# A change to a kernel

A Trainium2 kernel in raw Bass. Each change is traced through the code before it is run; then its result is given, and at the end why.

## The inputs

From the reference program:

~~~python
D_MODEL = 1024
BATCH = 1
SEQ = 1024
DEPTH = 1
DEC_BATCH = 1
DEC_SEQ = 64
PAST_LEN = 512
CHUNK = 64
N_META = 16
HEAD_DIM = 64
R_HEADS = 8
R_WIDTH = R_HEADS * HEAD_DIM
DECAY_LORA = 64
AAA_LORA = 64
GATE_LORA = 128
R_COLS = 3 * R_WIDTH + DECAY_LORA + AAA_LORA + GATE_LORA
LNX_EPS = 64e-5
A_HEADS = 8
A_KV_HEADS = 2
A_GROUP = A_HEADS // A_KV_HEADS
A_WIDTH = A_HEADS * HEAD_DIM
A_KV_WIDTH = A_KV_HEADS * HEAD_DIM
WINDOW = 128
WIN_CHUNKS = WINDOW // CHUNK
SCALE = HEAD_DIM ** -0.5
N_BUCKETS = 32
MAX_DISTANCE = 128
MIX_WIDTH = R_WIDTH + A_WIDTH
IN_COLS = R_COLS + A_WIDTH + 2 * A_KV_WIDTH
D_FF = 4 * D_MODEL
NORM_EPS = 1e-6
NEG = -1e30
kernel_name = 'hymba_rwkv7_swa_sink_stream_step'
~~~

The reference program's inputs, by name, type and shape:

~~~text
x_prompt: float32 [1, 1024, 1024]
x_sample: float32 [1, 64, 1024]
state_wkv: float32 [1, 1, 8, 64, 64]
state_shift: float32 [1, 1, 1, 1792]
cache_win_k: float32 [1, 1, 128, 2, 64]
cache_win_v: float32 [1, 1, 128, 2, 64]
cache_meta_k: float32 [1, 1, 16, 2, 64]
cache_meta_v: float32 [1, 1, 16, 2, 64]
meta_tokens: float32 [16, 1024]
rel_bias: float32 [32, 8]
norm1: float32 [1, 1024]
w_in: float32 [1, 1024, 2560]
mu_shift: float32 [1, 1792]
w0: float32 [1, 512]
w2: float32 [1, 64, 512]
a0: float32 [1, 512]
a2: float32 [1, 64, 512]
g2: float32 [1, 128, 512]
k_k: float32 [1, 512]
k_a: float32 [1, 512]
r_k: float32 [1, 8, 64]
lnx_w: float32 [1, 512]
lnx_b: float32 [1, 512]
q_norm: float32 [1, 64]
k_norm: float32 [1, 64]
attn_sink: float32 [1, 8]
attn_out_norm: float32 [1, 512]
w_out: float32 [1, 1024, 1024]
norm2: float32 [1, 1024]
w_up: float32 [1, 1024, 4096]
w_down: float32 [1, 4096, 1024]
~~~

## The kernel

This version passes the check below. Parts that the changes do not touch are left out, as marked.

~~~python
from contextlib import ExitStack
import numpy as np
import concourse.bass as bass
from concourse import mybir
F32 = mybir.dt.float32
F32R = mybir.dt.float32r
ALU = mybir.AluOpType
ACT = mybir.ActivationFunctionType
AX_X = mybir.AxisListType.X
P = 128
D_MODEL, SEQ, N_META, DEC_SEQ = 1024, 1024, 16, 64
HD = 64
PAD = 48
T = PAD + N_META + SEQ + DEC_SEQ
NT = T // P
S0 = T - DEC_SEQ
KT = D_MODEL // P
RT = 14
# ... lines 19 to 22 left out
KEPT = [(64, 320), (384, 384), (768, 384)]
# ... lines 24 to 31 left out
NROW = 78
class Count:
    def __init__(self, sem, per=1):
        self.sem, self.per = sem, per
    def n(self, step, k=0):
        return step * self.per + (k + 1)
def build_program(nc, i, o):
    with ExitStack() as whole:
        used = []
        def sem(name, per=1):
            used.append(nc.alloc_semaphore(name))
            return Count(used[-1], per)
# ... lines 44 to 47 left out
        def sb(name, shape, dt=F32, ctx=whole, side="left"):
            return ctx.enter_context(nc.sbuf_tensor(name, shape, dt, side=side))
# ... lines 50 to 52 left out
        par = sb("par", [P, NROW])
        eps = sb("eps", [P, 4])
        last_p = sb("last_p", [P, 2, RT])
        w_stage = sb("w_stage", [P, 2, KT, P])
        bank = [whole.enter_context(nc.psum_tensor(f"bank{b}", [P, 512], F32)) for b in range(8)]
        projected = whole.enter_context(ExitStack())
        proj = sb("proj", [P, NU, T], F32, projected)
        biased = whole.enter_context(ExitStack())
        bias = sb("bias", [P, 3, 4, 144], F32, biased, "right")
# ... lines 62 to 73 left out
        s = dict(sem=sem, sb=sb, proj=proj, ident=ident, ones=ones, ones_bd=ones_bd, par=par, eps=eps, last_p=last_p,
                 w_stage=w_stage, bank=bank, col=col, bias=bias, wa=wa,
# ... lines 76 to 85 left out
def three_pass(pe, out, hi, lo, x_hi, x_lo, first, last):
    pe.matmul(out, hi, x_hi, start=first, stop=False)
    pe.matmul(out, hi, x_lo, start=False, stop=False)
    return pe.matmul(out, lo, x_hi, start=False, stop=last)
def phase_project(nc, i, o, s):
    sem, sb, proj, ident, ones_bd, par, eps = (s[k] for k in "sem sb proj ident ones_bd par eps".split())
    w_stage, bank, col, last_p = (s[k] for k in "w_stage bank col last_p".split())
    with ExitStack() as ctx:
# ... lines 94 to 102 left out
        stat = sb("stat", [P, NT], F32, ctx)
        diff = sb("diff", [P, T], F32, ctx)
        nsq = diff[:].rearrange("p (g c) -> p g c", g=3)
# ... lines 106 to 108 left out
        NX = 4
        x_tok = [lent(b) for b in range(NX)]
        x_nrm = [lent(4 + b) for b in range(2)]
        x_scl = [lent(6 + b) for b in range(2)]
# ... lines 113 to 115 left out
        x_in = [sem(f"x_in{b}", 16) for b in range(NX)]
        b_in, bvec_t, bvec_c, bvec_out, toep = sem("bias_w_in"), sem("bvec_t"), sem("bvec_c"), sem("bvec_out"), sem("toep")
# ... lines 118 to 131 stand in the diff
        PAIR = (18, 19)
        ps, f = s["ps"], s["fills"]
        AR0, Bt, Kt, Z2, L2, enL, SQ, BB, KE = (s["prep"][n] for n in "AR0 Bt Kt Z2 L2 enL SQ BB KE".split())
        tiny, reset, wa, masks_in = s["tiny"], s["reset"], s["wa"], s["masks_in"]
        def in_pair(pos, g):
            return 3 * PAIR[0] + 2 * g + 1 + PAIR.index(pos)
# ... lines 138 to 144 left out
        with nc.Block() as block:
            @block.sync
            def _(sp):
# ... lines 148 to 184 left out
                for hl in range(2):
                    half = slice(64 * hl, 64 * hl + 64)
                    sp.dma_start(bias[half, 2, :, 16:144], toeplitz(hl, 79, -1, 128)).then_inc(toep.sem, 16)
                    for var, off, step in ((0, 127, -1), (1, 63, -1), (2, 0, 0)):
                        sp.dma_start(bias[half, var, :, 0:16], toeplitz(hl, off, step, 16)).then_inc(toep.sem, 16)
# ... lines 190 to 194 left out
            def _(pool):
                for v, e in enumerate((EPS, LNX_EPS, 1.0, -0.5)):
                    pool.memset(eps[:, v:v + 1], e)
                pool.memset(tiny[:], 1e-35).then_inc(pads.sem, 1)
# ... lines 199 to 205 stand in the diff
                pool.memset(bias[:, 0, :, 16:80], NEG).then_inc(pads.sem, 1)
                pool.wait_ge(toep.sem, 128)
                pool.tensor_copy(bias[:, 1, :, 16:144], bias[:, 2, :, 16:144])
                pool.tensor_copy(bias[:, 0, :, 80:144], bias[:, 2, :, 80:144])
                pool.wait_ge(ps["L_ok"].sem, ps["L_ok"].n(0))
                pool.tensor_tensor(L2[:, 512:1024], L2[:, 0:512], Z2[:, 0:512], ALU.subtract).then_inc(ps["lx_ok"].sem, 1)
            @block.scalar
            def _(act):
                def hi(pos, slot, w=None):
# ... lines 215 to 217 left out
                    act.activation(w_hi[slot][:], w_stage[:, slot], ACT.Copy).then_inc(whi_ok.sem, 1)
# ... lines 219 to 226 left out
                def head_squares(m):
                    for g, (c, n) in enumerate(GROUPS):
                        act.wait_ge(acc_read.sem, acc_read.n(m, g))
                        if m > 0:
                            act.wait_ge(nrm_ok.sem, nrm_ok.n(3 * m - 3 + g))
                        act.activation(nsq[:, g, 0:n], proj[:, 14 + m, c:c + n], ACT.Square).then_inc(sq_ok.sem, 1)
                def head_rstd(m):
# ... lines 234 to 241 stand in the diff
                    act.activation(x_part(0, t // 3)[:, :, P * (t % 3):P * (t % 3) + P], x_nrm[t % 2].rearrange("p (k c) -> p k c", k=KT),
# ... lines 243 to 245 left out
                for t in range(NT):
                    b = t % 2
# ... lines 248 to 259 stand in the diff
                        hi(t // 2 - 2, t // 2 - 2)
# ... lines 261 to 273 left out
                hi(7, 1)
                evac(6, 0, 13)
                hi(8, 0)
# ... lines 277 to 283 stand in the diff
                    act.wait_ge(low.sem, low.n(k + 1))
                    act.activation(v, v, ACT.Exp, scale=-1.0).then_inc(low.sem, 1)
                    k += 3
                with act.Fori(1, 5) as it:
                    hi(it * 2 + FIRST, 1, it * 16 + 96)
                    evac(it * 2 + (FIRST - 1), 0, it * 2 - 1)
# ... lines 290 to 334 left out
            def _(dve):
                gain = col("n1", 0, 8).unsqueeze(2)
                def x_gain(t):
                    dve.wait_ge(x_turned.sem, x_turned.n(t))
                    for h in range(2):
                        src = bank[4 + 2 * (t % 2) + h][:].rearrange("p (k c) -> p k c", k=4)
                        dve.tensor_tensor(x_nrm[t % 2].rearrange("p (k c) -> p k c", k=KT)[:, 4 * h:4 * h + 4], src,
                                          gain[:, 4 * h:4 * h + 4].to_broadcast([P, 4, P]), ALU.mult).then_inc(x_gained.sem, 1)
                def x_lower(t):
                    dve.wait_ge(xhi_ok.sem, xhi_ok.n(t))
                    at = slice(P * (t % 3), P * (t % 3) + P)
                    dve.tensor_tensor(x_part(1, t // 3)[:, :, at], x_nrm[t % 2].rearrange("p (k c) -> p k c", k=KT),
                                      x_part(0, t // 3)[:, :, at].bitcast(F32), ALU.subtract).then_inc(xlo_ok.sem, 1)
                    dve.wait_ge(xlo_ok.sem, xlo_ok.n(t))
                def lo(pos, slot):
# ... lines 350 to 352 left out
                    dve.tensor_tensor(w_lo[:, slot], w_stage[:, slot], w_hi[slot][:].bitcast(F32), ALU.subtract).then_inc(wlo_ok.sem, 1)
                def mix(pos, u):
                    dve.wait_ge(acc_read.sem, in_pair(pos, 2) if isinstance(pos, int) and pos in PAIR else acc_read.n(pos, 2))
# ... lines 356 to 371 stand in the diff
                for t in range(NT):
                    if t == 1:
                        dve.wait_ge(par_t.sem, par_t.n(0))
                        dve.tensor_copy(par[:], bank[3][:, 0:NROW]).then_inc(par_ok.sem, 1)
# ... lines 376 to 437 left out
            def _(pe):
# ... lines 439 to 446 left out
                def product(pos, slot, g, ks):
                    c, n = GROUPS[g]
                    at = slice(c - 384 * g, c - 384 * g + n)
                    for k in ks:
                        mm = three_pass(pe, bank[3 * slot + g][:, 0:n], w_hi[slot][:, k], w_lo[:, slot, k],
                                        x_part(0, g)[:, k, at], x_part(1, g)[:, k, at], k == 0, k == KT - 1)
                    return mm
                def unit(pos, slot):
                    pe.wait_ge(wlo_ok.sem, wlo_ok.n(pos))
                    for g in range(3):
                        if not isinstance(pos, int) or pos >= 2:
                            pe.wait_ge(acc_read.sem, acc_read.n(pos - 2, g))
                        product(pos, slot, g, range(KT)).then_inc(acc_full.sem, 1)
                def head_sums(m):
                    for g, (c, n) in enumerate(GROUPS):
# ... lines 462 to 468 stand in the diff
                    pe.sem_inc(f.read[b], 1)
# ... lines 470 to 483 left out
                product(0, 0, 0, range(4, 8)).then_inc(acc_full.sem, 1)
                turn(7)
                turn(8)
                for g in (1, 2):
                    pe.wait_ge(xlo_ok.sem, xlo_ok.n(3 * g + 2))
                    product(0, 0, g, range(KT)).then_inc(acc_full.sem, 1)
# ... lines 490 to 494 left out
                with pe.Fori(0, 5) as it:
                    for sl in range(2):
# ... lines 497 to 505 stand in the diff
                        ma = pe.matmul(bank[f.bank("za*")][:, c], wa[64:128, c], proj[64:128, 12, 0:P], start=True, stop=True)
# ... lines 507 to 512 left out
                for g in range(3):
                    for pos in PAIR:
# ... lines 515 to 517 left out
                        product(pos, pos % 2, g, range(KT)).then_inc(acc_full.sem, 1)
# ... lines 519 to 522 left out
def phase_heads(nc, i, o, s):
    sem, sb, proj, ident, ones_bd, par, eps = (s[k] for k in "sem sb proj ident ones_bd par eps".split())
    bank, col, w_stage = s["bank"], s["col"], s["w_stage"]
    with ExitStack() as ctx:
# ... lines 527 to 553 left out
        bias = s["bias"]
        v = locals()
    tile_heads(nc, s, v, Setup(i, o, s, v), OutProjection(i, s), i, o)
class Setup:
    def __init__(self, i, o, s, v):
        self.i, self.o, self.s, self.v = i, o, s, v
        sem = s["sem"]
# ... lines 561 to 624 left out
        for name, src in (("wk_s", "ck"), ("wv_s", "cv")):
            act.dma_start(o[name].rearrange("a b t k d -> (a b t) (k d)")[0:64], i[src][64:128]).then_inc(self.outs.sem, 16)
    def scalar(self, act):
        v, bank = self.v, self.s["bank"]
        act.wait_ge(self.kv_t.sem, self.kv_t.n(1))
        for b in range(2):
            dst = self.kvo[b]
# ... lines 632 to 636 left out
        v, bank = self.v, self.s["bank"]
# ... lines 638 to 640 left out
    def tensor(self, pe):
        bank, proj, ident, last_p = (self.s[k] for k in "bank proj ident last_p".split())
# ... lines 643 to 648 left out
        bank, ident = self.s["bank"], self.s["ident"]
# ... lines 650 to 665 left out
        self.index, count = {}, [1] * 8
# ... lines 667 to 695 left out
def tile_heads(nc, s, v, setup, outp, i, o):
    sem, proj, ident, ones_bd, eps, bank, col = (s[k] for k in "sem proj ident ones_bd eps bank col".split())
    tri, lvl, reset, id2, wa, g2, bias, rk_bd, centre, tiny = (
# ... lines 699 to 740 left out
    LAST = NT - 1
# ... lines 742 to 1587 left out
class OutProjection:
    def __init__(self, i, s):
        sem, sb, proj = (s[k] for k in "sem sb proj".split())
# ... lines 1591 to 1595 left out
            self.hT, self.xn = sb("hT", [P, KT, T], F32, ctx), sb("xn", [P, 2, 384], F32, ctx)
# ... lines 1597 to 1605 left out
        self.uwh, self.uwl = sem("up_w_hi", 2), sem("up_w_lo", 2)
# ... lines 1607 to 1642 left out
        proj, w_stage = self.s["proj"], self.s["w_stage"]
# ... lines 1644 to 1647 left out
        w, c, dst = self.i["w_out"], slice(P * m, P * m + P), self.stage(m)
        for rows, k, src in ((slice(0, P), slice(0, 4), w[0:512, c].rearrange("(k p) c -> p k c", p=P)),
                             (slice(0, 64), slice(4, 8), w[512:768, c].rearrange("(k p) c -> p k c", p=64)),
                             (slice(64, P), slice(4, 8), w[768:1024, c].rearrange("(k p) c -> p k c", p=64))):
# ... lines 1652 to 1672 left out
    def rstd(self, act, g, read=None):
        eps = self.s["eps"]
        act.wait_ge(self.a_sum.sem, self.a_sum.n(g))
        act.activation(self.a_rstd(g), self.sum_bank(g), ACT.Ln, bias=eps[:, 0:1], scale=1.0 / 512).then_inc(self.a_ln.sem, 1)
# ... lines 1677 to 1679 left out
        act.activation(self.a_rstd(g), self.a_rstd(g), ACT.Exp, scale=-0.5).then_inc(self.a_rs_ok.sem, 1)
# ... lines 1681 to 1690 left out
        act.activation(self.uw[0][:, h], self.s["w_stage"][:, h], ACT.Copy).then_inc(self.uwh.sem, 1)
    def up_lower(self, dve, h):
        dve.wait_ge(self.uwh.sem, self.uwh.n(0, h))
        dve.tensor_tensor(self.uw[1][:, h], self.s["w_stage"][:, h], self.uw[0][:, h].bitcast(F32), ALU.subtract).then_inc(self.uwl.sem, 1)
# ... lines 1695 to 1731 left out
    def scaled(self, dve, g):
        dve.wait_ge(self.a_rs_ok.sem, self.a_rs_ok.n(g))
        for t in range(4):
            a = self.a_rows(g)[:, t]
            last = dve.scalar_tensor_tensor(out=a, in0=a, scalar=self.s["col"]("an", t), in1=self.a_rstd(g), op0=ALU.mult, op1=ALU.mult)
# ... lines 1737 to 1779 left out
    def half(self, pe, k, h):
# ... lines 1781 to 1797 left out
    def attention(self, pe, k):
# ... lines 1799 to 1803 left out
        mm = self.half(pe, k, 1)
# ... lines 1805 to 1807 left out
        for t in range(3 * g, 3 * g + 3):
            if m == 0:
                pe.wait_ge(self.xs_in[t % 3].sem, 16 * (t // 3 + 1))
            lo = 64 if t == 0 else 0
# ... lines 1812 to 1841 left out
def norm_square(act, s, v, k):
    g, m = k // KT, k % KT
    c, n = KEPT[g]
    if m == 0:
        if g == 2:
            act.wait_ge(v["ln_ok"].sem, v["ln_ok"].n(0))
        dst = v["acc"][:, g % 2, 0:n]
    else:
# ... lines 1850 to 1853 left out
        dst = v["sq"][:, m % 2, 0:n]
    act.activation(dst, v["hT"][:, m, c:c + n], ACT.Square).then_inc(v["sq_ok"].sem, 1)
# ... lines 1856 to 1861 left out
    pool.wait_ge(v["sq_ok"].sem, v["sq_ok"].n(k))
    if m > 1:
        pool.wait_ge(v["sq_added"].sem, v["sq_added"].n(7 * g + m - 2))
    pool.tensor_tensor(acc, acc, v["sq"][:, m % 2, 0:n], ALU.add).then_inc(v["sq_added"].sem, 1)
# ... lines 1866 to 1871 left out
    pe.matmul(s["bank"][6 + g % 2][:, 0:n], s["ones"][:], v["acc"][:, g % 2, 0:n], start=True, stop=True).then_inc(v["sum_ok"].sem, 1)
def norm_rstd(act, s, v, g):
    n = KEPT[g][1]
    rs = v["rs"][:, 0:n]
    act.wait_ge(v["sum_ok"].sem, v["sum_ok"].n(g))
    if g > 0:
        act.wait_ge(v["nrm_ok"].sem, v["nrm_ok"].n(KT * g - 1))
    act.activation(rs, s["bank"][6 + g % 2][:, 0:n], ACT.Ln, bias=s["eps"][:, 0:1], scale=1.0 / D_MODEL).then_inc(v["ln_ok"].sem, 1)
    act.wait_ge(v["ln_ok"].sem, v["ln_ok"].n(g))
    act.activation(rs, rs, ACT.Exp, scale=-0.5).then_inc(v["rs_ok"].sem, 1)
# ... lines 1882 to 1884 left out
    dve.wait_ge(v["rs_ok"].sem, v["rs_ok"].n(g))
    if k >= 2:
        dve.wait_ge(v["nlo_ok"].sem, v["nlo_ok"].n(k - 2))
    dve.scalar_tensor_tensor(out=v["xn"][:, k % 2, 0:n], in0=v["hT"][:, m, c:c + n], scalar=s["col"]("n2", m),
                             in1=v["rs"][:, 0:n], op0=ALU.mult, op1=ALU.mult).then_inc(v["nrm_ok"].sem, 1)
def norm_upper(act, s, v, k):
    c, n = KEPT[k // KT]
    act.wait_ge(v["nrm_ok"].sem, v["nrm_ok"].n(k))
    act.activation(upper(s, k % KT, c, n), v["xn"][:, k % 2, 0:n], ACT.Copy).then_inc(v["nhi_ok"].sem, 1)
def norm_lower(dve, s, v, k):
    c, n = KEPT[k // KT]
    dve.wait_ge(v["nhi_ok"].sem, v["nhi_ok"].n(k))
    dve.tensor_tensor(lower(s, k % KT, c, n), v["xn"][:, k % 2, 0:n], upper(s, k % KT, c, n).bitcast(F32),
                      ALU.subtract).then_inc(v["nlo_ok"].sem, 1)
def up_fetch(sp, i, s, u, slot):
    w = i["w_up"].rearrange("(k p) c -> p k c", p=P)
    sp.dma_start(s["w_stage"][:, slot], w[:, :, bass.ds(u * P, P)]).then_inc(s["up_in"][slot].sem, 16)
def mlp(nc, i, o, s, v):
# ... lines 1903 to 1914 stand in the diff
        dw_hi = sb("dw_hi", [P, 2, D_MODEL], F32R, ctx)
# ... lines 1916 to 1923 stand in the diff
            body(0, 0)
            with eng.Fori(1, NB - 1) as it:
                body(it, 0)
            body(NB - 1, 0)
# ... lines 1928 to 1933 stand in the diff
                (range(19, 20), 4), (range(20, 21), 5), (range(21, 24), None))
        def dn_bank(b, j):
            return j % 6 if not is_last(b) or j < KT else 2 + j % 4
        def is_first(b):
            return isinstance(b, int) and b == 0
        def is_last(b):
            return isinstance(b, int) and b == NB - 1
        with nc.Block() as block:
            @block.sync
            def _(sp):
                def up(b):
                    for h in range(2):
                        sp.wait_ge(uwh.sem, uwh.n(b - 1, h))
                        sp.wait_ge(uwl.sem, uwl.n(b - 1, h))
                        up_fetch(sp, i, s, b * 2 + h, h)
                def down(b):
                    for h in range(2):
# ... lines 1951 to 1956 stand in the diff
                    down(b)
                    if not is_last(b):
                        up(b + 1)
                blocks(sp, body)
                yp, ys_ = o["y_prompt"].rearrange("a t d -> (a t) d"), o["y_sample"].rearrange("a t d -> (a t) d")
                for t in range(NT):
                    sp.wait_ge(y_act.sem, y_act.n(t))
                    sp.wait_ge(y_dve.sem, y_dve.n(t))
                    src, stored = y_tok[t % 4], y_out[t % 4].sem
                    if t == 0:
                        sp.dma_start(yp[0:64], src[0:64]).then_inc(stored, 16)
# ... lines 1968 to 1974 left out
            def y_room(eng, t):
                if t >= 4:
                    eng.wait_ge(y_out[t % 4].sem, 16 * (t // 4))
                else:
                    w_split = dwl if t < 2 else uwl
                    eng.wait_ge(w_split.sem, w_split.n(NB - 1, 1))
            @block.scalar
            def _(act):
                def up_weights(b):
                    for h in range(2):
                        act.wait_ge(up_in[h].sem, up_in[h].n(b, 15))
                        if not is_first(b):
                            act.wait_ge(up_full.sem, up_full.n(b - 1, place(3 * h + 2)))
                        act.activation(uw_hi[:, h], w_stage[:, h], ACT.Copy).then_inc(uwh.sem, 1)
                def down_weights(b):
# ... lines 1990 to 1999 stand in the diff
                        if not is_first(b) or at >= 2:
# ... lines 2001 to 2013 stand in the diff
                    norm_upper(act, s, v, k)
# ... lines 2015 to 2023 stand in the diff
                    act.wait_ge(y_full.sem, y_full.n(t))
                    y_room(act, t)
# ... lines 2026 to 2051 stand in the diff
                    norm_lower(dve, s, v, k)
                def store(t):
                    w = slice(0, 64) if t == 0 else slice(0, P)
                    dve.wait_ge(y_full.sem, y_full.n(t))
                    y_room(dve, t)
# ... lines 2057 to 2067 stand in the diff
                    if t is not None:
                        store(t)
                for t in range(6, NT):
# ... lines 2071 to 2077 stand in the diff
                    for at in range(6):
                        k = ORDER[at]
                        h, g = k // 3, k % 3
                        c, n = KEPT[g]
# ... lines 2082 to 2088 stand in the diff
                            norm_sum(pe, s, v, NK - 1)
                        elif is_first(b) and at == 2:
                            pe.wait_ge(outp.read.sem, outp.read.n(NK - 1))
                        for kt in range(KT):
                            mm = three_pass(pe, bank[k][:, 0:n], uw_hi[:, h, kt], uw_lo[:, h, kt], upper(s, kt, c, n),
                                            lower(s, kt, c, n), kt == 0, kt == KT - 1)
                        mm.then_inc(up_full.sem, 1)
                def down(b, js):
                    for j in js:
                        g, m = j // KT, j % KT
                        c, n = KEPT[g]
                        if j == 0:
                            pe.wait_ge(dwl.sem, dwl.n(b, 1))
                        if m == 0:
                            pe.wait_ge(u_lo_ok.sem, u_lo_ok.n(b, (2, 3, 5)[g]))
                        if j < 6:
                            pe.wait_ge(up_read.sem, up_read.n(b, place(j)))
                        elif not is_last(b) or j < KT:
                            pe.wait_ge(dn_add.sem, dn_add.n(b, j - 6))
                        else:
                            pe.wait_ge(dn_add.sem, dn_add.n(b, j - 4))
                        for h in range(2):
# ... lines 2111 to 2116 stand in the diff
                        pe.wait_ge(y_act.sem, y_act.n(t - 2))
                        pe.wait_ge(y_dve.sem, y_dve.n(t - 2))
                    lo = 64 if t == 0 else 0
                    for m in range(KT):
                        mm = pe.transpose(bank[y_bank(t) + m // 4][0:P - lo, P * (m % 4):P * (m % 4) + P],
                                          hT[:, m, P * t + lo:P * t + P], ident[:])
                    mm.then_inc(y_full.sem, 1)
# ... lines 2124 to 2130 stand in the diff
                    if t is not None:
# ... lines 2132 to 2134 left out
_OUTS = [("y_prompt", (1, SEQ, D_MODEL)), ("y_sample", (1, 64, D_MODEL)), ("wkv_p", (1, 1, 8, 64, 64)),
# ... lines 2136 to 2165 left out
def parameter_rows(inputs):
# ... lines 2167 to 2169 left out
    for name, (_, count) in ROWS.items():
        a = inputs[source.get(name, name)].reshape(-1)
        if name == "an":
            a = a.reshape(2, 4, HD).transpose(1, 0, 2)
        elif name in ("qn", "kn"):
            a = np.concatenate([a, a])
        rows.append(a.reshape(count, P))
    return np.concatenate(rows)
# ... lines 2178 to 2184 stand in the diff
                 rel=("rel_bias", (32, 8)), w_in=("w_in", (D_MODEL, NU * P)), w2=("w2", (64, 512)), a2=("a2", (64, 512)),
                 g2=("g2", (P, 512)), sink=("attn_sink", (1, 8)), w_out=("w_out", (D_MODEL, D_MODEL)), w_up=("w_up", (D_MODEL, FF)),
                 w_down=("w_down", (FF, D_MODEL)))
# ... lines 2188 to 2199 left out
~~~

## The check

Each version is built for the chip and then run in the instruction-level simulator with its race detector on. The run must end, and the outputs must be finite and agree with the reference within bounds. A version can fail by a data race, a semaphore race, a deadlock, NaN or inf, wrong values, a read of memory that it has not written, or a refusal by the build. The simulator fills memory that was never written with NaN and refuses most reads of bytes that still belong to an earlier tile.

## Change 1, to the kernel above

~~~diff
--- before.py
+++ after.py
@@ -118,14 +118,14 @@
         bias, bv_dram = s["bias"], s["bv_dram"]
         pads = sem("pads")
         par_t, par_ok = sem("par_t"), sem("par_ok")
-        x_sq, x_ln, x_rstd, x_scaled = sem("x_sq"), sem("x_ln"), sem("x_rstd"), sem("x_scaled")
+        x_stat, x_scaled = sem("x_stat", 3), sem("x_scaled")
         x_turned, x_gained = sem("x_turned"), sem("x_gained", 2)
         xhi_ok, xlo_ok = sem("xhi_ok"), sem("xlo_ok")
         w_in_sem = [sem("w_loaded0"), sem("w_loaded1")]
         whi_ok, wlo_ok = sem("whi_ok"), sem("wlo_ok")
         acc_full, acc_read = sem("acc_full", 3), sem("acc_read", 3)
-        d_ok, d_fix, mixed = sem("d_ok"), sem("d_fix"), sem("mixed")
-        sq_ok, sum_ok, ln_ok, rs_ok, nrm_ok = (sem(n) for n in ("sq_ok", "sum_ok", "ln_ok", "rs_ok", "nrm_ok"))
+        mixed = sem("mixed", 3)
+        sq_ok, sum_ok, rs_ok, nrm_ok = sem("sq_ok"), sem("sum_ok"), sem("rs_ok", 2), sem("nrm_ok")
         low = sem("low_rank")
         w_cols = i["w_in"].rearrange("(k p) c -> p k c", p=P)
         FIRST = 7
@@ -199,7 +199,7 @@
                 pool.dma_start(rel, i["rel"]).then_inc(b_in.sem, 16)
                 pool.dma_start(onehot, i["c_bucket"]).then_inc(b_in.sem, 16)
                 for t in range(NT):
-                    pool.wait_ge(x_rstd.sem, x_rstd.n(t))
+                    pool.wait_ge(x_stat.sem, x_stat.n(t, 2))
                     pool.tensor_scalar(x_scl[t % 2], x_tok[t % NX], stat[:, t:t + 1], 1.0, ALU.mult, ALU.mult).then_inc(x_scaled.sem, 1)
                 pool.memset(s["ones"][:], 1.0)
                 pool.memset(proj[:, :, 0:PAD], 0.0)
@@ -234,8 +234,8 @@
                     for g, (c, n) in enumerate(GROUPS):
                         k = 3 * m + g
                         act.wait_ge(sum_ok.sem, sum_ok.n(k))
-                        act.activation(nsq[:, g, 0:n], bank[6 + k % 2][:, 0:n], ACT.Ln, bias=eps[:, 0:1], scale=1.0 / HD).then_inc(ln_ok.sem, 1)
-                        act.wait_ge(ln_ok.sem, ln_ok.n(k))
+                        act.activation(nsq[:, g, 0:n], bank[6 + k % 2][:, 0:n], ACT.Ln, bias=eps[:, 0:1], scale=1.0 / HD).then_inc(rs_ok.sem, 1)
+                        act.wait_ge(rs_ok.sem, rs_ok.n(k, 0))
                         act.activation(nsq[:, g, 0:n], nsq[:, g, 0:n], ACT.Exp, scale=-0.5).then_inc(rs_ok.sem, 1)
                 def x_upper(t):
                     act.wait_ge(x_gained.sem, x_gained.n(t, 1))
@@ -248,12 +248,12 @@
                     act.wait_ge(x_in[t % NX].sem, 16 * (t // NX + 1))
                     if t >= 2:
                         act.wait_ge(x_turned.sem, x_turned.n(t - 2))
-                    act.activation(x_scl[b], x_tok[t % NX], ACT.Square, accum_out=stat[:, t:t + 1]).then_inc(x_sq.sem, 1)
-                    act.wait_ge(x_sq.sem, x_sq.n(t))
+                    act.activation(x_scl[b], x_tok[t % NX], ACT.Square, accum_out=stat[:, t:t + 1]).then_inc(x_stat.sem, 1)
+                    act.wait_ge(x_stat.sem, x_stat.n(t, 0))
                     act.activation(stat[:, t:t + 1], stat[:, t:t + 1], ACT.Ln, bias=eps[:, 0:1],
-                                   scale=1.0 / D_MODEL).then_inc(x_ln.sem, 1)
-                    act.wait_ge(x_ln.sem, x_ln.n(t))
-                    act.activation(stat[:, t:t + 1], stat[:, t:t + 1], ACT.Exp, scale=-0.5).then_inc(x_rstd.sem, 1)
+                                   scale=1.0 / D_MODEL).then_inc(x_stat.sem, 1)
+                    act.wait_ge(x_stat.sem, x_stat.n(t, 1))
+                    act.activation(stat[:, t:t + 1], stat[:, t:t + 1], ACT.Exp, scale=-0.5).then_inc(x_stat.sem, 1)
                     if t >= 2:
                         x_upper(t - 2)
                     if t in (4, 6):
@@ -277,7 +277,7 @@
                 evac(7, 1, 0)
                 k = 0
                 for n, (v, scale) in enumerate(((proj[0:64, 12, PAD:T], -2.0), (proj[:, 13, PAD:T], -1.0))):
-                    act.wait_ge(mixed.sem, mixed.n(n))
+                    act.wait_ge(mixed.sem, mixed.n(n, 2))
                     act.activation(v, v, ACT.Exp, scale=scale).then_inc(low.sem, 1)
                     act.wait_ge(low.sem, low.n(k))
                     act.activation(v, v, ACT.Ln, bias=eps[0:v.shape[0], 2:3]).then_inc(low.sem, 1)
@@ -356,16 +356,16 @@
                     pu = proj[:, u] if isinstance(u, int) else proj[:, bass.ds(u, 1)].rearrange("p a n -> p (a n)")
                     dve.tensor_tensor(diff[:, PAD:T], pu[:, PAD - 1:T - 1], pu[:, PAD:T], ALU.subtract)
                     dve.tensor_copy(last_p[:, 0, bass.ds(u, 1)], pu[:, S0 - 1:S0])
-                    dve.tensor_copy(last_p[:, 1, bass.ds(u, 1)], pu[:, T - 1:T]).then_inc(d_ok.sem, 1)
-                    dve.wait_ge(d_ok.sem, d_ok.n(pos - 5))
-                    dve.tensor_tensor(diff[:, S0:S0 + 1], par[:, bass.ds(u, 1)], pu[:, S0:S0 + 1], ALU.subtract).then_inc(d_fix.sem, 1)
-                    dve.wait_ge(d_fix.sem, d_fix.n(pos - 5))
+                    dve.tensor_copy(last_p[:, 1, bass.ds(u, 1)], pu[:, T - 1:T]).then_inc(mixed.sem, 1)
+                    dve.wait_ge(mixed.sem, mixed.n(pos - 5, 0))
+                    dve.tensor_tensor(diff[:, S0:S0 + 1], par[:, bass.ds(u, 1)], pu[:, S0:S0 + 1], ALU.subtract).then_inc(mixed.sem, 1)
+                    dve.wait_ge(mixed.sem, mixed.n(pos - 5, 1))
                     dve.scalar_tensor_tensor(out=pu[:, PAD:T], in0=diff[:, PAD:T], scalar=par[:, bass.ds(u + ROWS["mu"][0], 1)],
                                              in1=pu[:, PAD:T], op0=ALU.mult, op1=ALU.add).then_inc(mixed.sem, 1)
-                    dve.wait_ge(mixed.sem, mixed.n(pos - 5))
+                    dve.wait_ge(mixed.sem, mixed.n(pos - 5, 2))
                 def head_norm(m):
                     for g, (c, n) in enumerate(GROUPS):
-                        dve.wait_ge(rs_ok.sem, rs_ok.n(3 * m + g))
+                        dve.wait_ge(rs_ok.sem, rs_ok.n(3 * m + g, 1))
                         dve.scalar_tensor_tensor(out=proj[:, 14 + m, c:c + n], in0=proj[:, 14 + m, c:c + n],
                                                  scalar=col("kn" if m == 4 else "qn"), in1=nsq[:, g, 0:n],
                                                  op0=ALU.mult, op1=ALU.mult).then_inc(nrm_ok.sem, 1)
@@ -462,7 +462,7 @@
                         k = 3 * m + g
                         pe.wait_ge(sq_ok.sem, sq_ok.n(k))
                         if k >= 2:
-                            pe.wait_ge(ln_ok.sem, ln_ok.n(k - 2))
+                            pe.wait_ge(rs_ok.sem, rs_ok.n(k - 2, 0))
                         pe.matmul(bank[6 + k % 2][:, 0:n], ones_bd[:], nsq[:, g, 0:n], start=True, stop=True).then_inc(sum_ok.sem, 1)
                 for b in range(8):
                     pe.sem_inc(f.full[b], 1)
@@ -497,9 +497,9 @@
                         unit(it * 2 + (FIRST + sl), 1 - sl)
                 unit(17, 1)
                 def first_z():
-                    pe.wait_ge(ln_ok.sem, ln_ok.n(14))
+                    pe.wait_ge(rs_ok.sem, rs_ok.n(14, 0))
                     pe.wait_ge(s["wa_in"].sem, 32)
-                    pe.wait_ge(mixed.sem, mixed.n(3))
+                    pe.wait_ge(mixed.sem, mixed.n(3, 2))
                     for p in range(4):
                         c = slice(P * p, P * p + P)
                         mw = pe.matmul(bank[f.bank("zw*")][:, c], wa[0:64, c], proj[0:64, 12, 0:P], start=True, stop=True)
@@ -1903,12 +1903,15 @@
     sem, sb, ident, w_stage, bank, up_in = (s[k] for k in "sem sb ident w_stage bank up_in".split())
     proj, hT = s["proj"], v["hT"]
     NB = FT // 2
+    NF = KT + 7 * 4
     dn_in = [sem(f"down_loaded{b}", 16) for b in range(2)]
     outp = s["outp"]
     (uw_hi, uw_lo), uwh, uwl, NK = outp.uw, outp.uwh, outp.uwl, outp.NK
     dwh, dwl = (sem(n, 2) for n in "down_w_hi down_w_lo".split())
     up_full, up_read, sqr, u_hi_ok, u_lo_ok = (sem(n, 6) for n in "up_full up_read up_squared u_hi_ok u_lo_ok".split())
-    dn_full, dn_add = sem("down_full", 24), sem("down_added", 24)
+    dn_full, dn_add = sem("down_full", NF), sem("down_added", NF)
+    s_ok, t_ok, st_hi_ok, st_lo_ok = sem("s_summed", 4), sem("t_summed", 4), sem("st_hi_ok", 8), sem("st_lo_ok", 8)
+    combined = sem("combined")
     y_full, y_act, y_dve, y_out = sem("y_full"), sem("y_act"), sem("y_dve"), [sem(f"y_stored{b}", 16) for b in range(4)]
     with ExitStack() as ctx:
         sb("uw", [P, 2, 2, KT, P], F32, ctx)
@@ -1916,8 +1919,14 @@
         sb("sums", [P, KT, T], F32, ctx), sb("normed", [P, 2, 384], F32, ctx)
         dw_lo = sb("dw_lo", [P, 2, D_MODEL], F32R, ctx)
         u_hi, u_lo = (sb(f"u_{n}", [P, 2, T], F32R, ctx) for n in ("hi", "lo"))
+        s_hi, s_lo = (sb(f"s_{n}", [P, 4, 512], F32R, ctx) for n in ("hi", "lo"))
+        t_hi, t_lo = (sb(f"t_{n}", [P, 3, 384], F32R, ctx) for n in ("hi", "lo"))
+        common, kept32 = sb("common", [P, 4, 384], F32, ctx), sb("kept32", [P, 2, 384], F32, ctx)
         d_stage = proj[:, 12:14, 0:D_MODEL]
-        relu, u32 = v["sq"], v["xn"]
+        s32 = proj[:, 18, 0:1024].rearrange("p (a c) -> p a c", a=2)
+        relu, xn = v["sq"], v["xn"]
+        u32 = [xn[:, 0], xn[:, 1], v["rs"], kept32[:, 0], kept32[:, 1], xn[:, 0]]
+        b11, b21, b12, b22 = u32[1], u32[3], u32[4], u32[5]
         y_tok = [d_stage[:, 0], d_stage[:, 1], w_stage[:, 0].rearrange("p k c -> p (k c)"),
                  w_stage[:, 1].rearrange("p k c -> p (k c)")]
         def blocks(eng, body):
@@ -1928,6 +1937,17 @@
         ORDER = (0, 1, 3, 4, 2, 5)
         def place(k):
             return ORDER.index(k)
+        (C1, N1), (C2, N2) = KEPT[1], KEPT[2]
+        one, two = slice(C1, C1 + N1), slice(C2, C2 + N2)
+        BANK0 = (6, 7, 0, 1, 3, 4, 6, 7)
+        SET_A, SET_B = (0, 1, 3, 4), (2, 5, 6, 7)
+        S1, S3, S2, S4 = range(4)
+        T1, T3, T2, T4 = range(4)
+        F1, F2, F5, F7, F3, F4, F6 = range(KT, NF, 4)
+        def t_parts(n):
+            return (u_hi[:, 0, two], u_lo[:, 0, two]) if n == T1 else (t_hi[:, n - 1], t_lo[:, n - 1])
+        def t_sum(n):
+            return (b11, b12, b22, b21)[n]
         def y_bank(t):
             return 6 if t % 2 == 0 else 0
         LAST = ((range(0, 11), 0), (range(11, 12), 1), (range(12, 13), 2), (range(13, 19), 3),
@@ -1951,6 +1971,7 @@
                         if not is_first(b):
                             sp.wait_ge(dwh.sem, dwh.n(b - 1, h))
                             sp.wait_ge(dwl.sem, dwl.n(b - 1, h))
+                            sp.wait_ge(s_ok.sem, s_ok.n(b - 1, S4))
                         src = i["w_down"].rearrange("(f p) c -> p f c", p=P)[:, bass.ds(b * 2 + h, 1)]
                         sp.dma_start(d_stage[:, h:h + 1], src).then_inc(dn_in[h].sem, 16)
                 def body(b, _):
@@ -1990,10 +2011,10 @@
                     for h in range(2):
                         act.wait_ge(dn_in[h].sem, dn_in[h].n(b, 15))
                         if not is_first(b):
-                            act.wait_ge(dn_full.sem, dn_full.n(b - 1, 23))
+                            act.wait_ge(dn_full.sem, dn_full.n(b - 1, NF - 1))
                         act.activation(dw_hi[:, h], d_stage[:, h], ACT.Copy).then_inc(dwh.sem, 1)
-                def hidden(b):
-                    for at in range(6):
+                def hidden(b, ats):
+                    for at in ats:
                         k = ORDER[at]
                         h, e, (c, n) = k // 3, at % 2, KEPT[k % 3]
                         act.wait_ge(up_full.sem, up_full.n(b, at))
@@ -2001,13 +2022,28 @@
                             act.wait_ge(sqr.sem, sqr.n(b, at - 2))
                         act.activation(relu[:, e, 0:n], bank[k][:, 0:n], ACT.Relu).then_inc(up_read.sem, 1)
                         act.wait_ge(up_read.sem, up_read.n(b, at))
-                        if not is_first(b) or at >= 2:
-                            act.wait_ge(u_lo_ok.sem, u_lo_ok.n(b, at - 2))
-                        act.activation(u32[:, e, 0:n], relu[:, e, 0:n], ACT.Square).then_inc(sqr.sem, 1)
+                        if at == 0 and not is_first(b):
+                            act.wait_ge(st_lo_ok.sem, st_lo_ok.n(b - 1, 4 + T4))
+                        elif at == 5:
+                            act.wait_ge(u_lo_ok.sem, u_lo_ok.n(b, 0))
+                        act.activation(u32[at][:, 0:n], relu[:, e, 0:n], ACT.Square).then_inc(sqr.sem, 1)
+                        if k == 2 and not is_last(b):
+                            act.sem_inc(u_hi_ok.sem, 1)
+                            continue
                         act.wait_ge(sqr.sem, sqr.n(b, at))
                         if not is_first(b):
-                            act.wait_ge(dn_full.sem, dn_full.n(b - 1, 23))
-                        act.activation(u_hi[:, h, c:c + n], u32[:, e, 0:n], ACT.Copy).then_inc(u_hi_ok.sem, 1)
+                            act.wait_ge(dn_full.sem, dn_full.n(b - 1, NF - 1))
+                        act.activation(u_hi[:, h, c:c + n], u32[at][:, 0:n], ACT.Copy).then_inc(u_hi_ok.sem, 1)
+                def s_upper(b, ns):
+                    for n in ns:
+                        act.wait_ge(s_ok.sem, s_ok.n(b, n))
+                        if not is_first(b):
+                            act.wait_ge(dn_full.sem, dn_full.n(b - 1, NF - 1))
+                        act.activation(s_hi[:, n], s32[:, int(n == S3)], ACT.Copy).then_inc(st_hi_ok.sem, 1)
+                def t_upper(b):
+                    for n in (T1, T3, T2, T4):
+                        act.wait_ge(t_ok.sem, t_ok.n(b, n))
+                        act.activation(t_parts(n)[0], t_sum(n), ACT.Copy).then_inc(st_hi_ok.sem, 1)
                 outp.scalar(act, (), (NK + 1,))
                 norm_rstd(act, s, v, 2)
                 for k in range(2 * KT, 3 * KT):
@@ -2015,9 +2051,17 @@
                 act.wait_ge(v["nlo_ok"].sem, v["nlo_ok"].n(3 * KT - 1))
                 def body(b, _):
                     down_weights(b)
-                    hidden(b)
-                    if not is_last(b):
-                        up_weights(b + 1)
+                    if is_last(b):
+                        hidden(b, range(6))
+                        return
+                    s_upper(b, (S1, S3))
+                    hidden(b, (0, 1))
+                    s_upper(b, (S2,))
+                    hidden(b, (2, 3))
+                    s_upper(b, (S4,))
+                    hidden(b, (4, 5))
+                    t_upper(b)
+                    up_weights(b + 1)
                 blocks(act, body)
                 for t in range(NT):
                     w = slice(0, 64) if t == 0 else slice(0, P)
@@ -2026,26 +2070,67 @@
                     act.activation(y_tok[t % 4][w, 0:512], bank[y_bank(t)][w, :], ACT.Copy).then_inc(y_act.sem, 1)
             @block.vector
             def _(dve):
-                def up_weights(b):
-                    for h in range(2):
-                        dve.wait_ge(uwh.sem, uwh.n(b, h))
-                        dve.tensor_tensor(uw_lo[:, h], w_stage[:, h], uw_hi[:, h].bitcast(F32), ALU.subtract).then_inc(uwl.sem, 1)
                 def down_weights(b):
                     for h in range(2):
                         dve.wait_ge(dwh.sem, dwh.n(b, h))
                         dve.tensor_tensor(dw_lo[:, h], d_stage[:, h], dw_hi[:, h].bitcast(F32), ALU.subtract).then_inc(dwl.sem, 1)
-                def hidden(b):
-                    for at in range(6):
+                def hidden(b, ats):
+                    for at in ats:
                         k = ORDER[at]
-                        h, e, (c, n) = k // 3, at % 2, KEPT[k % 3]
+                        h, (c, n) = k // 3, KEPT[k % 3]
+                        if k == 2 and not is_last(b):
+                            dve.sem_inc(u_lo_ok.sem, 1)
+                            continue
                         dve.wait_ge(u_hi_ok.sem, u_hi_ok.n(b, at))
-                        dve.tensor_tensor(u_lo[:, h, c:c + n], u32[:, e, 0:n], u_hi[:, h, c:c + n].bitcast(F32),
+                        dve.tensor_tensor(u_lo[:, h, c:c + n], u32[at][:, 0:n], u_hi[:, h, c:c + n].bitcast(F32),
                                           ALU.subtract).then_inc(u_lo_ok.sem, 1)
+                def s_lower(b, ns):
+                    for n in ns:
+                        dve.wait_ge(st_hi_ok.sem, st_hi_ok.n(b, n))
+                        dve.tensor_tensor(s_lo[:, n], s32[:, int(n == S3)], s_hi[:, n].bitcast(F32), ALU.subtract).then_inc(st_lo_ok.sem, 1)
+                def t_first(b):
+                    dve.wait_ge(sqr.sem, sqr.n(b, 4))
+                    dve.tensor_tensor(b11, b12, b11, ALU.subtract).then_inc(t_ok.sem, 1)
+                def t_others(b):
+                    dve.tensor_tensor(b12, b22, b12, ALU.subtract).then_inc(t_ok.sem, 1)
+                    dve.wait_ge(t_ok.sem, t_ok.n(b, T1))
+                    dve.tensor_tensor(b22, b22, b11, ALU.subtract).then_inc(t_ok.sem, 1)
+                    dve.wait_ge(t_ok.sem, t_ok.n(b, T2))
+                    dve.tensor_tensor(b21, b21, b22, ALU.subtract).then_inc(t_ok.sem, 1)
+                def t_lower(b, n):
+                    hi, lo = t_parts(n)
+                    dve.wait_ge(st_hi_ok.sem, st_hi_ok.n(b, 4 + n))
+                    dve.tensor_tensor(lo, t_sum(n), hi.bitcast(F32), ALU.subtract).then_inc(st_lo_ok.sem, 1)
                 def add(b, js):
                     for j in js:
                         m, (c, n) = j % KT, KEPT[j // KT]
                         dve.wait_ge(dn_full.sem, dn_full.n(b, j))
-                        dve.tensor_tensor(hT[:, m, c:c + n], hT[:, m, c:c + n], bank[dn_bank(b, j)][:, 0:n], ALU.add).then_inc(dn_add.sem, 1)
+                        src = bank[dn_bank(b, j) if is_last(b) else BANK0[j]][:, 0:n]
+                        dve.tensor_tensor(hT[:, m, c:c + n], hT[:, m, c:c + n], src, ALU.add).then_inc(dn_add.sem, 1)
+                def add_product(b, first, banks, to):
+                    for m in range(4):
+                        dve.wait_ge(dn_full.sem, dn_full.n(b, first + m))
+                        if first == F7:
+                            dve.wait_ge(dn_add.sem, dn_add.n(b, F5 + m))
+                        src, dst = bank[banks[m]][:, 0:384], to(m)
+                        if first == F1 and is_first(b):
+                            dve.tensor_copy(dst, src).then_inc(dn_add.sem, 1)
+                        else:
+                            dve.tensor_tensor(dst, dst, src, ALU.add).then_inc(dn_add.sem, 1)
+                def add_products(b):
+                    add_product(b, F1, SET_A, lambda m: common[:, m])
+                    add_product(b, F2, SET_A, lambda m: hT[:, m, one])
+                    add_product(b, F5, SET_B, lambda m: hT[:, 4 + m, two])
+                    add_product(b, F7, SET_A, lambda m: hT[:, 4 + m, two])
+                    add_product(b, F3, SET_B, lambda m: hT[:, m, two])
+                    add_product(b, F4, SET_A, lambda m: hT[:, 4 + m, one])
+                    add_product(b, F6, SET_B, lambda m: common[:, m])
+                def combine(m):
+                    if m == 0:
+                        dve.wait_ge(dn_add.sem, dn_add.n(NB - 2, NF - 1))
+                    for dst in (hT[:, m, two], hT[:, 4 + m, one], hT[:, 4 + m, two]):
+                        last = dve.tensor_tensor(dst, dst, common[:, m], ALU.add)
+                    last.then_inc(combined.sem, 1)
                 outp.vector(dve, (NK + 1,))
                 for k in range(2 * KT, 3 * KT):
                     norm_apply(dve, s, v, k)
@@ -2057,11 +2142,26 @@
                     dve.tensor_copy(y_tok[t % 4][w, 512:1024], bank[y_bank(t) + 1][w, :]).then_inc(y_dve.sem, 1)
                 def body(b, _):
                     down_weights(b)
-                    hidden(b)
-                    if not is_last(b):
-                        add(b, range(0, KT))
-                        up_weights(b + 1)
-                        add(b, range(KT, 3 * KT))
+                    if is_last(b):
+                        for m in range(4):
+                            hidden(b, (m,))
+                            combine(m)
+                        hidden(b, (4, 5))
+                        dve.wait_ge(combined.sem, combined.n(3))
+                        return
+                    s_lower(b, (S1, S3))
+                    hidden(b, (0, 1))
+                    s_lower(b, (S2,))
+                    hidden(b, (2, 3))
+                    s_lower(b, (S4,))
+                    hidden(b, (4,))
+                    t_first(b)
+                    hidden(b, (5,))
+                    t_others(b)
+                    for n in (T1, T3, T2, T4):
+                        add(b, range(2 * n, 2 * n + 2))
+                        t_lower(b, n)
+                    add_products(b)
                 blocks(dve, body)
                 for js, t in LAST:
                     add(NB - 1, js)
@@ -2071,7 +2171,28 @@
                     store(t)
             @block.gpsimd
             def _(pool):
+                def sums(b):
+                    for h in range(2):
+                        pool.wait_ge(dn_in[h].sem, dn_in[h].n(b, 15))
+                    if not is_first(b):
+                        pool.wait_ge(st_lo_ok.sem, st_lo_ok.n(b - 1, S4))
+                    pool.tensor_tensor(s32[:, 0], d_stage[:, 0, 512:1024], d_stage[:, 1, 512:1024], ALU.add).then_inc(s_ok.sem, 1)
+                    pool.tensor_tensor(s32[:, 1], d_stage[:, 0, 0:512], d_stage[:, 0, 512:1024], ALU.subtract).then_inc(s_ok.sem, 1)
+                    pool.wait_ge(st_lo_ok.sem, st_lo_ok.n(b, S1))
+                    pool.tensor_tensor(s32[:, 0], s32[:, 0], d_stage[:, 0, 0:512], ALU.subtract).then_inc(s_ok.sem, 1)
+                    pool.wait_ge(st_lo_ok.sem, st_lo_ok.n(b, S2))
+                    pool.tensor_tensor(s32[:, 0], d_stage[:, 1, 0:512], s32[:, 0], ALU.subtract).then_inc(s_ok.sem, 1)
+                def up_weights(b):
+                    for h in range(2):
+                        pool.wait_ge(uwh.sem, uwh.n(b, h))
+                        pool.tensor_tensor(uw_lo[:, h], w_stage[:, h], uw_hi[:, h].bitcast(F32), ALU.subtract).then_inc(uwl.sem, 1)
+                def body(b):
+                    sums(b)
+                    up_weights(b + 1)
                 norm_add(pool, s, v, NK - 1)
+                body(0)
+                with pool.Fori(1, NB - 1) as it:
+                    body(it)
             @block.tensor
             def _(pe):
                 def up(b):
@@ -2082,7 +2203,7 @@
                         if g == 0:
                             pe.wait_ge(uwl.sem, uwl.n(b, h))
                         if not is_first(b):
-                            pe.wait_ge(dn_add.sem, dn_add.n(b - 1, 18 + k))
+                            pe.wait_ge(dn_add.sem, dn_add.n(b - 1, F4 + SET_A.index(k) if k in SET_A else F6 + SET_B.index(k)))
                         elif g == 2:
                             pe.wait_ge(v["nlo_ok"].sem, v["nlo_ok"].n(3 * KT - 1))
                         if is_first(b) and at == 1:
@@ -2111,6 +2232,65 @@
                             mm = three_pass(pe, bank[dn_bank(b, j)][:, 0:n], dw_hi[:, h, P * m:P * m + P], dw_lo[:, h, P * m:P * m + P],
                                             u_hi[:, h, c:c + n], u_lo[:, h, c:c + n], h == 0, h == 1)
                         mm.then_inc(dn_full.sem, 1)
+                def down_first(b):
+                    c, n = KEPT[0]
+                    for m in range(KT):
+                        if m == 0:
+                            pe.wait_ge(dwl.sem, dwl.n(b, 1))
+                            pe.wait_ge(u_lo_ok.sem, u_lo_ok.n(b, 2))
+                        if m >= 6:
+                            pe.wait_ge(dn_add.sem, dn_add.n(b, m - 6))
+                        elif m >= 2:
+                            pe.wait_ge(up_read.sem, up_read.n(b, place(BANK0[m])))
+                        elif not is_first(b):
+                            pe.wait_ge(dn_add.sem, dn_add.n(b - 1, F6 + 2 + m))
+                        for h in range(2):
+                            mm = three_pass(pe, bank[BANK0[m]][:, 0:n], dw_hi[:, h, P * m:P * m + P], dw_lo[:, h, P * m:P * m + P],
+                                            u_hi[:, h, c:c + n], u_lo[:, h, c:c + n], h == 0, h == 1)
+                        mm.then_inc(dn_full.sem, 1)
+                def plain(h, half):
+                    return [w[:, h, 512 * half:512 * half + 512] for w in (dw_hi, dw_lo)]
+                def summed(n):
+                    return s_hi[:, n], s_lo[:, n]
+                def product(b, weights, moved, banks, m, opens, closes):
+                    c = slice(P * m, P * m + P)
+                    mm = three_pass(pe, bank[banks[m]][:, 0:384], weights[0][:, c], weights[1][:, c], moved[0], moved[1], opens, closes)
+                    mm.then_inc(dn_full.sem, 1)
+                def down_products(b):
+                    b11_, b21_, b22_ = ((u_hi[:, h, g], u_lo[:, h, g]) for h, g in ((0, one), (1, one), (1, two)))
+                    pe.wait_ge(u_lo_ok.sem, u_lo_ok.n(b, 1))
+                    for m in range(4):
+                        pe.wait_ge(dn_add.sem, dn_add.n(b, 2 + m))
+                        product(b, plain(0, 0), b11_, SET_A, m, True, False)
+                    pe.wait_ge(u_lo_ok.sem, u_lo_ok.n(b, 3))
+                    for m in range(4):
+                        pe.wait_ge(dn_add.sem, dn_add.n(b, F1 + m))
+                        product(b, plain(1, 0), b21_, SET_A, m, False, True)
+                    pe.wait_ge(st_lo_ok.sem, st_lo_ok.n(b, S1))
+                    pe.wait_ge(st_lo_ok.sem, st_lo_ok.n(b, 4 + T1))
+                    for m in range(4):
+                        if m < 2:
+                            pe.wait_ge(up_read.sem, up_read.n(b, place(SET_B[m])))
+                        else:
+                            pe.wait_ge(dn_add.sem, dn_add.n(b, 4 + m))
+                        product(b, summed(S1), t_parts(T1), SET_B, m, True, False)
+                    pe.wait_ge(st_lo_ok.sem, st_lo_ok.n(b, S3))
+                    pe.wait_ge(st_lo_ok.sem, st_lo_ok.n(b, 4 + T3))
+                    for m in range(4):
+                        pe.wait_ge(dn_add.sem, dn_add.n(b, F2 + m))
+                        product(b, summed(S3), t_parts(T3), SET_A, m, True, False)
+                    pe.wait_ge(st_lo_ok.sem, st_lo_ok.n(b, S4))
+                    pe.wait_ge(u_lo_ok.sem, u_lo_ok.n(b, 5))
+                    for m in range(4):
+                        pe.wait_ge(dn_add.sem, dn_add.n(b, F5 + m))
+                        product(b, summed(S4), b22_, SET_B, m, False, True)
+                    pe.wait_ge(st_lo_ok.sem, st_lo_ok.n(b, 4 + T4))
+                    for m in range(4):
+                        pe.wait_ge(dn_add.sem, dn_add.n(b, F7 + m))
+                        product(b, plain(1, 1), t_parts(T4), SET_A, m, False, True)
+                    for m in range(4):
+                        pe.wait_ge(dn_add.sem, dn_add.n(b, F3 + m))
+                        product(b, summed(S2), t_parts(T2), SET_B, m, True, True)
                 def turn(t):
                     pe.wait_ge(dn_add.sem, dn_add.n(NB - 1, KT * (t // 3) + KT - 1))
                     if t >= 2:
@@ -2124,7 +2304,8 @@
                 def body(b, _):
                     up(b)
                     if not is_last(b):
-                        down(b, range(3 * KT))
+                        down_first(b)
+                        down_products(b)
                 blocks(pe, body)
                 for js, t in LAST:
                     down(NB - 1, js)
@@ -2178,7 +2359,7 @@
 def kernel(**inputs):
     import concourse.bacc as _bacc
     from concourse.bass_utils import run_bass_kernel_spmd as _run
-    nc = _bacc.Bacc("TRN2", target_bir_lowering=False, num_devices=1)
+    nc = _bacc.Bacc("TRN2", target_bir_lowering=False, num_devices=1, dynamic_dma_scratch_size=512)
     inputs = {name: np.asarray(a) for name, a in inputs.items()}
     names = dict(wkv=("state_wkv", (8, 64, 64)), ck=("cache_win_k", (P, P)),
                  cv=("cache_win_v", (P, P)), cmk=("cache_meta_k", (16, P)), cmv=("cache_meta_v", (16, P)),
~~~

### Trace

1. Hunks in order.
 - `x_sq`/`x_ln`/`x_rstd` merge into `x_stat` (per 3). `d_ok`/`d_fix`/`mixed` merge into `mixed` (per 3). `ln_ok` merges into `rs_ok` (per 2). The waits in Pool, Scalar, Vector and Tensor follow.
 - `mlp` gains `NF = 36`, `s_ok`, `t_ok`, `st_hi_ok`, `st_lo_ok`, `combined`; buffers `s_hi/s_lo`, `t_hi/t_lo`, `common`, `kept32`; and `s32` in `proj[:, 18]`.
 - Sync `down` adds a wait on `s_ok`.
 - Scalar: `hidden` is split and `s_upper`, `t_upper` are added. Vector: `s_lower`, the T sums, the product adds, `combine`. Pool: `sums` and `up_weights`.
 - Tensor: `down_first` and `down_products` for blocks 0..14; block 15 stays plain.
 - The DMA scratch is set to 512.

2. Merged counters. At t=0 `x_stat` goes 1, 2, 3; Pool waits `n(0,2)=3`. At t=8 the values are 25, 26, 27, and Pool waits 27. All increments come from Scalar, whose queue is strict FIFO. For `rs_ok`, k=14 gives Ln 29 and Exp 30; `first_z` waits 29, matching the old `ln_ok.n(14)`. Vector's `head_norm` waits for the Exp value. For `mixed`, pos 5 gives 1, 2, 3 with a wait after each, and Scalar waits `n(0,2)=3`. The counts agree. Uses in left-out lines cannot be checked.

3. Algebra. Name the weights A11=`plain(0,0)`, A12=`plain(1,0)`, A21=`plain(0,1)`, A22=`plain(1,1)`. Pool makes S1=A21+A22, S3=A11−A21, then S2=S1−A11, then S4=A12−S2. `s_ok` numbers these 0,1,2,3, as `S1, S3, S2, S4 = range(4)` says. Since `ORDER=(0,1,3,4,2,5)`, `u32[1],[3],[4],[5]` are B11, B21, B12, B22. Vector makes T1=B12−B11, T3=B22−B12, T2=B22−T1 and B21−T2, and `t_sum` lists b11, b12, b22, b21 in that order.

4. Products and targets. Tensor issues P1, P2 on top, P5, P7, P3 on P5, P4 on P7, P6, with indices 8,12,16,20,24,28,32, equal to F1,F2,F5,F7,F3,F4,F6. The upper half of `one` gets P1+P2. The upper half of `two` gets P5+P3+common. The lower half of `one` gets P7+A22(B21−T2)+common. The lower half of `two` gets P5+P7+common. With common=P1+P6 these are the Winograd identities. The signs agree, because the reversed T4 is added instead of subtracted.

5. Is `common` written before it is read? In block 0, F1 uses `tensor_copy`. F6 then adds, and Tensor has passed `dn_add.n(b, F1 + m)` before P2. For block 1, Tensor's `up` and `down_first` wait for F6+0..3 before F1's banks fill. Block 15's `combine(0)` waits for `dn_add.n(14, 35)`, and `combined.n(3)` precedes the plain adds.

6. Banks in a middle block.
 - `BANK0=(6,7,0,1,3,4,6,7)`: m=0,1 wait for the previous F6+2, F6+3 (banks 6,7); m=2..5 wait for `up_read`; m=6,7 wait for adds 0,1.
 - P1 on 0,1,3,4 waits for adds 2..5.
 - P5 on 2,5 waits for `up_read`, and on 6,7 for adds 6,7.
 - P2 waits for F1, P7 for F2, P3 for F5, P4 for F7, P6 for F3.
 - The next `up` waits for F4+i on 0,1,3,4, and for F6+0, F6+1 on 2,5.

 Reading between `closes=False` and the next `opens=False` is a synchronised read of a partial sum, which the Trainium skill's PSUM page says hardware allows. No second `start` clears those banks' bits in between.

7. `u32` reuse. `u32[0]` and `u32[5]` share `xn[:, 0]`. Scalar's Square at 5 waits `u_lo_ok.n(b, 0)`, so Vector has read the first value. At 0 of the next block Scalar waits `st_lo_ok.n(b-1, 7)`, after every T read. `t_first` reads B12 after `sqr.n(b, 4)`; its overwrite of B11 follows `u_lo` at 1, because Vector's earlier wait for `st_hi_ok.n(b, S4)` needs Pool's S4, which needs `st_lo_ok` S2, issued after `u_lo` at 1. The later read-after-write pairs have `t_ok` waits.

8. `s32`. Pool overwrites slot 0 with S2 after `st_lo_ok` S1, and with S4 after `st_lo_ok` S2. Slot 1 is rewritten next block after `st_lo_ok.n(b-1, S4)`. `d_stage` is reloaded only after `dwh`, `dwl` and all four `s_ok`. Whether `proj[:, 18]` is free depends on left-out lines.

9. Skipped split at 4. Scalar does `act.sem_inc(u_hi_ok.sem, 1)` after waiting for relu 4, and relu 4 completes after the split at 3, so order holds. Vector does `dve.sem_inc(u_lo_ok.sem, 1)` after `s_lower(b, (S4,))`. Does anything force the `u_lo` writes at 2 and 3 to be complete? The wait `st_hi_ok.n(b, S4)` needs Scalar's S4 copy and Pool's S4, which in turn needs `st_lo_ok` S2, issued before the split at 2. Neither depends on `u_lo` 2 or 3. The PSUM page warns that a sequencer-only increment can fire while earlier engine instructions are in flight. On paper Tensor's `u_lo_ok.n(b, 2)` could count this increment early. Tensor's wait for index 3 has cover, since `dn_add.n(b, 5)` came from a later Vector instruction. In time, Scalar performs a Copy and Vector a further subtraction dispatch between them, so an early crossing needs `u_lo` 2 to be very late. Whether the checker treats `sem_inc` as ordered on its queue is not shown. This stays open as a possible C.

10. Progress. Vector's S waits need Scalar's `s_upper`, which needs Pool's sums and the previous block's `dn_full` 35. Tensor finishes those before `up(b)`. Pool's `up_weights(b+1)` needs Scalar's copies after `t_upper`; these need `t_ok`, issued before Vector's g0 adds. Sync's `down(b+1)` needs S4 of b, independent of `up(b+2)`. Pool runs b=0 and 1..14, making `uwl` through block 15. No cycle appears.

11. Last block. The Scalar and Vector branches run all six splits, without the skip. The s and t counters are not incremented there. `dn_add.n(15, j)` counts from 15·36=540, the right base. `turn(0)` uses banks 6,7 long after the F6 adds.

12. Space and operands. New storage is 16384+9216+6144+3072=34816 B per partition, while the scratch shrinks. The total cannot be formed from the printed lines. Pool's new operands are all SBUF.

13. Weighing. Algebra, numbering, banks and reuse close. The riskiest new access is Tensor's read of `u_lo` behind `u_lo_ok.n(b, 2)`. The subtraction's own `.then_inc(u_lo_ok.sem, 1)` closes it except against the early `dve.sem_inc`, which is only possible and not certain. The forecast is a pass, with a semaphore race as the main alternative and lack of space next.

Verdict before the run: it passes the check (chance of passing: 68 in 100).

### Result

The version failed with a semaphore race.

~~~text
SemaphoreRace: DVE (I-11225) increments semaphore 241:u_lo_ok from 4 to 5 and is not ordered after PE (I-11879)'s wait for it >= 3, which can be met by DVE (I-11220) (incremented it to 3) and also by this update: on hardware the wait may pass after either.
~~~

## Trying a fix

Step 9 found this: `dve.sem_inc(u_lo_ok.sem, 1)` is I-11225, moving 4 to 5; I-11220 is the split at 2, counted by Tensor's wait for 3. Vector must first wait for `u_lo_ok.n(b, 3)`. Scalar's skip already waits for relu 4.

~~~diff
--- before.py
+++ after.py
@@ -2080,4 +2080,5 @@
                         h, (c, n) = k // 3, KEPT[k % 3]
                         if k == 2 and not is_last(b):
+                            dve.wait_ge(u_lo_ok.sem, u_lo_ok.n(b, 3))
                             dve.sem_inc(u_lo_ok.sem, 1)
                             continue
~~~

The wait for 6b+4 is met by Vector's own split at 3, already issued, so it adds no cycle and changes no count. The bare increment then follows the increments that Tensor's waits count. The main risk is a second fault hidden behind the first: Scalar's bare `u_hi_ok` increment, whose cover is relu 4 completing after the copy at 3, or a use of `proj[:, 18]` in left-out lines. Chance of passing: 82 in 100.

The patched version stopped with an error in the simulator.

~~~text
RuntimeError: Attempt to read from psum tensor bank0 but that data is in the middle of an accumulation group. 
~~~

### A second try, on top of the first

The first fault is gone; the message names another it hid. P1 goes to `bank0` (`SET_A[0]`) with `opens` True and `closes` False, so the third matmul of `three_pass` has `stop=False`. `add_product(b, F1, ...)` reads the bank after `dn_full`, while P2, which would close the group, waits for that very add. Step 6 took this for legal on the chip; the simulator refuses it. P5 before P3 and P7 before P4 repeat the slip. Each product needs a group closed before its read. Setting only `closes` would leave P2, P3 and P4 adding onto a closed group, resting on the simulator's treatment of that. Instead every product opens and closes its own group, and Vector adds P1, P5 and P7 to the second destination too.

~~~diff
--- before.py
+++ after.py
@@ -2109,5 +2109,5 @@
                         src = bank[dn_bank(b, j) if is_last(b) else BANK0[j]][:, 0:n]
                         dve.tensor_tensor(hT[:, m, c:c + n], hT[:, m, c:c + n], src, ALU.add).then_inc(dn_add.sem, 1)
-                def add_product(b, first, banks, to):
+                def add_product(b, first, banks, to, also=None):
                     for m in range(4):
                         dve.wait_ge(dn_full.sem, dn_full.n(b, first + m))
@@ -2115,4 +2115,6 @@
                             dve.wait_ge(dn_add.sem, dn_add.n(b, F5 + m))
                         src, dst = bank[banks[m]][:, 0:384], to(m)
+                        if also is not None:
+                            dve.tensor_tensor(also(m), also(m), src, ALU.add)
                         if first == F1 and is_first(b):
                             dve.tensor_copy(dst, src).then_inc(dn_add.sem, 1)
@@ -2120,8 +2122,8 @@
                             dve.tensor_tensor(dst, dst, src, ALU.add).then_inc(dn_add.sem, 1)
                 def add_products(b):
-                    add_product(b, F1, SET_A, lambda m: common[:, m])
+                    add_product(b, F1, SET_A, lambda m: common[:, m], lambda m: hT[:, m, one])
                     add_product(b, F2, SET_A, lambda m: hT[:, m, one])
-                    add_product(b, F5, SET_B, lambda m: hT[:, 4 + m, two])
-                    add_product(b, F7, SET_A, lambda m: hT[:, 4 + m, two])
+                    add_product(b, F5, SET_B, lambda m: hT[:, 4 + m, two], lambda m: hT[:, m, two])
+                    add_product(b, F7, SET_A, lambda m: hT[:, 4 + m, two], lambda m: hT[:, 4 + m, one])
                     add_product(b, F3, SET_B, lambda m: hT[:, m, two])
                     add_product(b, F4, SET_A, lambda m: hT[:, 4 + m, one])
@@ -2263,9 +2265,9 @@
                     for m in range(4):
                         pe.wait_ge(dn_add.sem, dn_add.n(b, 2 + m))
-                        product(b, plain(0, 0), b11_, SET_A, m, True, False)
+                        product(b, plain(0, 0), b11_, SET_A, m, True, True)
                     pe.wait_ge(u_lo_ok.sem, u_lo_ok.n(b, 3))
                     for m in range(4):
                         pe.wait_ge(dn_add.sem, dn_add.n(b, F1 + m))
-                        product(b, plain(1, 0), b21_, SET_A, m, False, True)
+                        product(b, plain(1, 0), b21_, SET_A, m, True, True)
                     pe.wait_ge(st_lo_ok.sem, st_lo_ok.n(b, S1))
                     pe.wait_ge(st_lo_ok.sem, st_lo_ok.n(b, 4 + T1))
@@ -2275,19 +2277,19 @@
                         else:
                             pe.wait_ge(dn_add.sem, dn_add.n(b, 4 + m))
-                        product(b, summed(S1), t_parts(T1), SET_B, m, True, False)
+                        product(b, summed(S1), t_parts(T1), SET_B, m, True, True)
                     pe.wait_ge(st_lo_ok.sem, st_lo_ok.n(b, S3))
                     pe.wait_ge(st_lo_ok.sem, st_lo_ok.n(b, 4 + T3))
                     for m in range(4):
                         pe.wait_ge(dn_add.sem, dn_add.n(b, F2 + m))
-                        product(b, summed(S3), t_parts(T3), SET_A, m, True, False)
+                        product(b, summed(S3), t_parts(T3), SET_A, m, True, True)
                     pe.wait_ge(st_lo_ok.sem, st_lo_ok.n(b, S4))
                     pe.wait_ge(u_lo_ok.sem, u_lo_ok.n(b, 5))
                     for m in range(4):
                         pe.wait_ge(dn_add.sem, dn_add.n(b, F5 + m))
-                        product(b, summed(S4), b22_, SET_B, m, False, True)
+                        product(b, summed(S4), b22_, SET_B, m, True, True)
                     pe.wait_ge(st_lo_ok.sem, st_lo_ok.n(b, 4 + T4))
                     for m in range(4):
                         pe.wait_ge(dn_add.sem, dn_add.n(b, F7 + m))
-                        product(b, plain(1, 1), t_parts(T4), SET_A, m, False, True)
+                        product(b, plain(1, 1), t_parts(T4), SET_A, m, True, True)
                     for m in range(4):
                         pe.wait_ge(dn_add.sem, dn_add.n(b, F3 + m))
~~~

All seven products close before Vector reads them, and the four destinations get the same sums. The added write precedes the counted add on Vector's queue, so `NF` and every index stay. F2, F3 and F4 touch the second destination only after `dn_full` of a product that waited for that add. The remaining risk is that the race detector does not carry the uncounted add through its successor, or values or a race in left-out lines; a pass is likely. Chance of passing: 86 in 100.

The patched version passed the check.

The passing run bears out both repairs together; the patched version was not run on a chip. The added wait puts the bare `u_lo_ok` increment behind the splits at 0 to 3. The second repair keeps all seven products but gives up the in-bank sums of P1 with P2, P5 with P3 and P7 with P4, for twelve more Vector adds in each block but the last. Closing the three opening groups alone might have kept those sums, a choice neither run tested. The second repair answers a rule of the simulator and removes no fault that a chip would meet.

## Why change 1 failed

The rule for the first fault comes from two sources. The PSUM page says semaphore ops run on the sequencer, which waits only for dispatch. The check requires that the increments a wait counts be the only ones that can meet it, unless another one is ordered after them or after the wait. Before the change every one of the six increments in a block was attached to the subtraction that wrote the data. A chip would be exposed as well: Tensor could multiply stale `u_lo`. Whether the timing ever lets it happen was not run.

The second rule is the simulator's: data in a PSUM bank may not be read while the accumulation group it is in is open, that is, before a matmul with `stop=True`. The PSUM page allows a synchronised read of a partial sum on hardware, so a semaphore wait is enough for the chip but not for this check. Before the change each `down` group ran over both `h` and closed with `h == 1` before `dn_full` was raised.

The trace in hindsight. Step 9 found the right pair: the wait at index 2 and the bare `dve.sem_inc`. It also showed that no wait covers the splits at 2 and 3. It then discounted this with "an early crossing needs `u_lo` 2 to be very late" and left the checker's view open. Duration was taken as a substitute for an order, against the PSUM warning quoted in the same step.

Step 13 then named the early `dve.sem_inc` as the one exception and set it aside as "only possible and not certain", although a possible early crossing is already the race. The printed `hidden`, `s_lower` and `down_first` already decided the case.

Step 6 noticed the reads between `closes=False` and the next `opens=False` and cleared them by what hardware allows. The check runs in a simulator, whose refusal of an open group was not weighed, and step 13 then counted the banks as closed.

The Scalar half of step 9 holds: `act.wait_ge(up_read.sem, up_read.n(b, at))` waits for relu 4, which follows the `u_hi` copy at 3 on a FIFO queue, and the patched version passes with that bare increment in place. The space doubt in step 13 is settled for the builder, since the patched version leaves the new allocations as they were. The recount of 34816 B agrees.

To carry over. When a skipped iteration keeps its count with a bare `sem_inc`, check for each wait that does not count it that it is ordered after the increments the wait counts, or after the wait itself. A wait for the completion of those increments, or of later work on the same FIFO engine queue, gives that order. Work merely issued in between, however long, does not. When PSUM is read between two matmul passes, check also that the first pass ends with `stop=True`: the simulator refuses a read inside an open group, even one that hardware allows.
